# A change to a kernel

A Trainium2 kernel in raw Bass. Each change is traced through the code before it is run; then its result is given, and at the end why.

## The inputs

From the reference program:

~~~python
D_MODEL = 1024
BATCH = 1
SEQ = 256
DEPTH = 2
DEC_BATCH = 8
DEC_SEQ = 4
PAST_LEN = 1024
PAGE_SIZE = 128
N_MIXERS = 2
N_ATTN_LAYERS = (DEPTH + 1) // 2
N_SGU_LAYERS = DEPTH // 2
N_HEADS = 8
QK_NOPE = 128
QK_ROPE = 64
V_HEAD = 128
Q_LORA = 384
KV_LORA = 256
ROPE_THETA = 10000.0
SOFTMAX_SCALE = (QK_NOPE + QK_ROPE) ** -0.5
QUERY_BLOCK = 128
SGU_CHUNK = 128
SGU_HALF = 3 * D_MODEL
SGU_GROUPS = 8
SGU_GROUP_DIM = SGU_HALF // SGU_GROUPS
N_EXPERT_GROUPS = 4
EXPERTS_PER_GROUP = 8
N_EXPERTS = N_EXPERT_GROUPS * EXPERTS_PER_GROUP
TOP_K_EXPERTS = 2
EXPERT_HIDDEN = 256
PLE_DIM = 256
RMS_EPS = 1e-6
LN_EPS = 1e-5
NEG_INF = -1e30
kernel_name = 'hybrid_mla_chunkgmlp_hmoe_step'
~~~

## The kernel

This version passes the check below. Parts that the changes do not touch are left out, as marked.

~~~python
from contextlib import ExitStack
import numpy as np
import concourse.bass as bass
from concourse import mybir
FP = mybir.dt.float32
I32 = mybir.dt.int32
ACT = mybir.ActivationFunctionType
ALU = mybir.AluOpType
AX = mybir.AxisListType
P = 128
D, KD = 1024, 8
NP_, NS_ = 256, 32
T = NP_ + NS_
TOK = [(0, 128), (128, 128), (256, 32)]
H, DEC_B, DEC_S = 8, 8, 4
QL, KV, RO = 384, 256, 64
PAST, PAGE = 1024, 128
PAGES = PAST // PAGE
SCALE = (128 + 64) ** -0.5
FF, FT = 3072, 24
LAG, OUT_K = 7, 17
# ... lines 22 to 28 left out
SLOT, RING = 2048, 12
ROW_POS = [7, 8, 9, 10, 11, 3, 4, 5]
SIDE_AT = [8, 9, 10, 15, 16, 17]
ROW_AFTER = [0, 0, 0, 0, 0, 4, 5, 6]
S_IN, S_QB, S_UK, S_UV, S_O = 0, 3, 6, 7, 8
S_PROJ = [12, 149]
S_MOE = [13, 150]
S_GATE = [109, 246]
S_SGU, S_OUT = 113, 137
# ... lines 38 to 44 stand in the diff
B_IN, G_V, B_V = 61, 109, 133
N_PAR = 157
# ... lines 47 to 52 stand in the diff
QL_BANK = (6, 7, 4, 5)
def place_slots():
    side = {}
    for L in range(2):
        for n in range(90):
            if n % 18 in SIDE_AT:
                side[S_PROJ[L] + n] = RING + SIDE_AT.index(n % 18)
    table, held, uses, main = [], {}, {}, 0
    for s in range(N_SLOTS):
# ... lines 62 to 66 left out
        table.append((pos, uses[pos], held.get(pos)))
# ... lines 68 to 70 left out
def build(nc, io):
    with ExitStack() as ctx:
        program(nc, io, ctx)
def program(nc, io, ctx):
    made = {}
    def sem(name):
        if name not in made:
            made[name] = ctx.enter_context(nc.semaphore(name))
        return made[name]
    def sb(name, shape, dt=FP):
        return ctx.enter_context(nc.sbuf_tensor(name + "_sb", shape, dt))
    ring_t = sb("ring", [P, RING * SLOT])
    h_t = sb("h", [P, KD, T])
    hn_t = sb("hn", [P, KD, T])
    const = sb("const", [P, N_CONST])
    par = sb("par", [P, N_PAR])
    w_r = sb("w_r", [P, 2, KD, G + NE])
    b_r = sb("b_r", [P, 2, G + NE])
    eps = sb("eps", [P, 3])
    pT = sb("std_rstd", [P, 2, T])
    std_t, rstd_t = pT[:, 0, :], pT[:, 1, :]
    ptab = sb("ptab", [1, DEC_B * PAGES], I32)
    cnt_i = sb("cnt_i", [P, 2], I32)
    tv = sb("tv", [P, 2, 3, 4])
    SCR = 21400
    scr = sb("scr", [P, SCR])
    ps = ctx.enter_context(nc.psum_tensor("ps", [P, 8, 512], FP))
    ident, ones = const[:, C_ID:C_ID + P], const[:, C_ONE:C_ONE + P]
    class Area:
        def __init__(self):
            self.at = 0
        def take(self, n, parts=P):
            a = scr[0:parts, self.at:self.at + n]
            self.at += n
            assert self.at <= SCR, self.at
            return a
# ... lines 107 to 137 left out
    M = Area()
# ... lines 139 to 148 left out
    M.at = FT * T
    sq_sum = scr[:, M.at:M.at + 3 * P]
    sq_in = scr[:, M.at + 3 * P:M.at + 3 * P + 2 * T].rearrange("p (b t) -> p b t", b=2)
    lgs = scr[0:G + NE, M.at + 3 * P + 2 * T:M.at + 6 * P + 2 * T]
    y_sb = M.take(2 * D).rearrange("p (b n) -> p b n", b=2)
# ... lines 154 to 158 left out
    row = M.take(6).rearrange("p (k t) -> p k t", k=2)
# ... lines 160 to 167 left out
    big0 = M.at
    assert big0 + 5 * SLOT <= SCR
    M.at = SCR - 5 * SLOT
    big = M.take(5 * SLOT)
    hn_tok = big[:, 0:3 * D].rearrange("p (t n) -> p t n", t=3)
    tail_gu = big[:, 0:4 * SLOT].rearrange("p (s n) -> p s n", s=4)
    tail_dn = [big[:, 4 * SLOT:5 * SLOT], hn_t[:, :, :].rearrange("p k t -> p (k t)")[:, 0:SLOT]]
    y_none = sg.rearrange("p b t -> p (b t)")[:, 0:D]
    side_slot = [big[:, 2 * SLOT:3 * SLOT], big[:, 3 * SLOT:4 * SLOT], big[:, 4 * SLOT:5 * SLOT],
                 hn_t[:, :, :].rearrange("p k t -> p (k t)")[:, 0:SLOT], big[:, 0:SLOT], big[:, SLOT:2 * SLOT]]
    y12 = big[:, 0:6 * D].rearrange("p (k t n) -> p k t n", k=2, t=3)
    R = Area()
    R.at = SCR - 5 * SLOT + 3 * D
# ... lines 181 to 193 left out
    mk = R.take(6).rearrange("p (k t) -> p k t", k=2)
    ik = R.take(6).rearrange("p (k t) -> p k t", k=2)
    dx = R.take(15)
    ex = R.take(15)
    gs = R.take(3)
    den = R.take(3)
    t192 = R.take(6 * NE).rearrange("p (k t e) -> p k t e", k=2, t=3)
# ... lines 201 to 208 stand in the diff
    mv = U.take(6).rearrange("p (t v) -> p t v", t=3)
# ... lines 210 to 220 stand in the diff
        pos = SLOT_AT[s][0]
        if pos >= RING:
            return side_slot[pos - RING][:, at:at + n]
        assert pos * SLOT + at + n <= RING * SLOT
        return ring_t[:, pos * SLOT + at:pos * SLOT + at + n]
    def full(s):
        pos, n, _ = SLOT_AT[s]
# ... lines 228 to 232 left out
    def owe(n):
        owed[0] += n
    def free_with(ins):
        if owed[0]:
            ins.then_inc(sem("slot_free"), owed[0])
            owed[0] = 0
        return ins
    def wait_slots(pe, s0, s1):
        for s in range(s0, s1):
            pe.wait_ge(*full(s))
    def key_full(chunk):
        return sem(f"late_keys{chunk}") if chunk in (5, 7) else sem(f"key_full{chunk % 4}")
    def load_keys(engine, chunk):
# ... lines 246 to 250 left out
        for b in range(4):
            for pg in range(2):
                at = (chunk // 4 * 4 + b) * PAGES + 2 * (chunk % 4) + pg
                page = engine.value_load(ptab[0:1, at:at + 1], min_val=0, max_val=io["n_phys"] - 1)
                engine.dma_start(key_buf[u][:, b, pg, :],
                                 io["key_pages"][bass.ds(page, 1)].rearrange("a p n -> (a p) n")
# ... lines 257 to 259 left out
    def _(sp):
        stream = io["stream"]
        def load_slot(s):
# ... lines 263 to 265 left out
            n = 512 if s == S_QB + 2 else SLOT
            sp.dma_start(ring(s, 0, n), stream[s][:, 0:n]).then_inc(full(s)[0], 16)
        sp.dma_start(h_t[:, :, :], io["x"]).then_inc(sem("x_in"), 16)
        sp.dma_start(ring(S_IN, 0, D), stream[S_IN][:, 0:D]).then_inc(sem("half_in"), 16)
        sp.dma_start(ring(S_IN, D, D), stream[S_IN][:, D:2 * D]).then_inc(full(S_IN)[0], 16)
        sp.dma_start(const[:, :], io["const"]).then_inc(sem("const_in"), 16)
        load_slot(S_IN + 1)
        sp.dma_start(aconst, io["aconst"]).then_inc(sem("aconst_in"), 16)
# ... lines 274 to 282 left out
        for s in range(RING, N_SLOTS):
            if s == RING + ROW_POS[5]:
                sp.wait_ge(sem("rows_free"), 8)
            for L in range(2):
                if s == S_PROJ[L] + SIDE_AT[0]:
                    if L == 0:
                        sp.wait_ge(sem("key_free"), 8)
                    else:
                        sp.wait_ge(sem("g_sb"), FT)
                        sp.wait_ge(sem("vs_ps"), 1)
# ... lines 293 to 302 left out
        for k in range(1, KD, 2):
            sp.wait_ge(sem("y_p"), k // 2 + 1)
            sp.dma_start(io["y_out"][:, k, :], hn_t[:, k, :]).then_inc(sem("out"), 16)
    @block.gpsimd
    def _(pool):
        def moe(L):
            pool.wait_ge(sem("h_sum"), 8 * H_STAGE[f"ffn{L}"] + KD)
# ... lines 310 to 395 left out
        for c in range(8):
            if ROW_AFTER[c]:
                pool.wait_ge(sem("slot_free"), ROW_AFTER[c])
            for b in range(4):
                for pg in range(2):
                    at = (4 * (c // 4) + b) * PAGES + 2 * (c % 4) + pg
# ... lines 402 to 410 left out
        for k in range(1, KD, 2):
            pool.wait_ge(sem("h_gain"), 8 * H_STAGE["fin"] + k + 1)
            pool.tensor_tensor(hn_t[:, k, :], hn_t[:, k, :], rstd_t[:, :], ALU.mult).then_inc(sem("y_p"), 1)
    @block.scalar
    def _(act):
        def square(src, dst):
            nc.scalar.activation(dst, src, ACT.Square).then_inc(sem("sq"), 1)
        def root(n, feats):
            act.wait_ge(sem("ss_ps"), n)
            nc.scalar.activation(std_t[:, :], bank(7, T), ACT.Sqrt, bias=eps[:, 0:1],
                                 scale=1.0 / feats).then_inc(sem("std"), 1)
        def square_h(name, k):
            act.wait_ge(sem("h_upd"), 8 * H_STAGE[name] + k + 1)
            if k >= 2:
                act.wait_ge(sem("h_sum"), 8 * H_STAGE[name] + k - 1)
            nc.scalar.activation(sq_in[:, k % 2, :], h_t[:, k, :], ACT.Square).then_inc(sem("h_sq"), 1)
        def root_h(name):
            act.wait_ge(sem("h_ss"), H_STAGE[name] + 1)
            nc.scalar.activation(std_t[:, :], bank(7, T), ACT.Sqrt, bias=eps[:, 0:1],
                                 scale=1.0 / D).then_inc(sem("h_std"), 1)
        act.dma_start(par[:, :], io["par"]).then_inc(sem("par_in"), 16)
        act.dma_start(ptab[:, :], io["ptab"]).then_inc(sem("par_in"), 16)
# ... lines 433 to 446 left out
        act.dma_start(io["ckv_out"], ckvT[:, :, :]).then_inc(sem("out"), 16)
        act.wait_ge(sem("kr_ckv"), 1)
        for a in range(2):
            act.dma_start(io["kr_out"][32 * a:32 * a + 32], kz[64 * a:64 * a + 32, 0, :]).then_inc(sem("out"), 16)
# ... lines 451 to 454 left out
        nc.scalar.activation(ckt[0:NS_, 2, :], ps[0:NS_, 7, 0:KV], ACT.Copy).then_inc(sem("ckt"), 1)
        act.dma_start(w_r[:, :, :, :], io["w_r"]).then_inc(sem("wr_in"), 16)
        act.dma_start(b_r[:, :, :], io["b_r"]).then_inc(sem("wr_in"), 16)
# ... lines 458 to 461 left out
        def exp_prompt(h):
# ... lines 463 to 466 left out
            nc.scalar.activation(p_p[:, u, 0:128], s_p[:, u, 0:128], ACT.Exp, bias=nmx[:, u, 0:1],
                                 scale=SCALE, accum_out=lsum[:, u, 0:1])
            nc.scalar.activation(p_p[:, u, 128:384], s_p[:, u, 128:384], ACT.Exp, bias=nmx[:, u, 1:2],
                                 scale=SCALE, accum_out=lsum[:, u, 1:2]).then_inc(sem("exp"), 1)
# ... lines 471 to 473 left out
        def exp_sample(r):
            act.wait_ge(sem("s_nmax"), r + 1)
            nc.scalar.activation(p_s[:, 0:PAST].rearrange("p (b n) -> p b n", b=2), ps[:, 4:6, :], ACT.Exp, bias=s_nmx,
                                 scale=SCALE, accum_out=s_l[:, 0:1])
# ... lines 478 to 498 left out
        def moe(L):
# ... lines 500 to 502 left out
            def copy_rows(half):
                for t, (t0, tn) in enumerate(TOK):
                    act.wait_ge(sem("hr_ps"), 2 * L + half + 1)
                    nc.scalar.activation(hn_tok[0:tn, t, 512 * half:512 * half + 512], ps[0:tn, 4 + t, :], ACT.Copy
                                         ).then_inc(sem("hr_a"), 1)
            for k in range(KD):
# ... lines 509 to 511 left out
                if k == 0:
                    act.dma_start(pT[:, :, :], io["p"][:, L]).then_inc(sem("pT_in"), 16)
# ... lines 514 to 517 left out
            act.wait_ge(sem("h_ss"), H_STAGE[ffn] + 1)
            nc.scalar.activation(tok_std, ps[:, 0, 0:3], ACT.Sqrt, bias=eps[:, 0:1], scale=1.0 / D).then_inc(sem("h_std"), 1)
            copy_rows(1)
            act.wait_ge(sem("hr_a"), 6 * L + 6)
            for t, (t0, tn) in enumerate(TOK):
                act.dma_start(hn_rows[L][t0:t0 + tn, :], hn_tok[0:tn, t, :]).then_inc(sem("hn_rows"), 16)
# ... lines 524 to 534 left out
            def silu(n, b, g):
                act.wait_ge(sem(f"h_ps{L}"), n)
                nc.scalar.activation(sil, ps[:, 2 + b, 0:FH], ACT.Silu, scale=g[:, 1:2]).then_inc(sem(f"sil{L}"), 1)
# ... lines 538 to 540 left out
            def copy_y(n, b, g):
                act.wait_ge(sem(f"y_ps{L}"), n)
                nc.scalar.activation(y_sb[:, b, 0:512], bank(5), ACT.Copy, scale=g[:, 0:1]).then_inc(sem(f"y_sb{L}"), 1)
            nc.scalar.activation(eps[:, 2:3], eps[:, 0:1], ACT.Silu)
# ... lines 545 to 567 left out
            nc.scalar.activation(eps[:, 2:3], eps[:, 0:1], ACT.Sqrt)
            for k in range(KD):
                square_h(ple, k)
                if L == 0 and k == 3:
                    act.wait_ge(sem("y_none"), 16)
                    for name, dst in (("ws", wsT), ("wss", wsS), ("bs", bs)):
                        act.dma_start(dst, io[name]).then_inc(sem("ws_in"), 16)
            root_h(ple)
            for m in range(KD):
                act.wait_ge(sem("pg_z"), 8 * L + m + 1)
# ... lines 578 to 596 stand in the diff
        act.dma_start(io["vs_out"], vsT).then_inc(sem("out"), 16)
        moe(1)
        for k in range(0, KD, 2):
            act.wait_ge(sem("y_d"), k // 2 + 1)
            act.dma_start(io["y_out"][:, k, :], hn_t[:, k, :]).then_inc(sem("out"), 16)
        act.wait_ge(sem("out"), 16 * (4 + KD))
    @block.vector
    def _(dve):
        done = [0]
        def link(ins):
            done[0] += 1
            ins.then_inc(sem("dve_step"), 1)
            dve.wait_ge(sem("dve_step"), done[0])
        def bc(a, shape):
            return a.to_broadcast(shape)
        def ffn_scales(L):
            if L == 0:
                dve.wait_ge(sem("wr_in"), 32)
                for j in range(2):
                    g0 = G_FFN[j]
                    nc.vector.tensor_tensor(w_r[:, j], w_r[:, j], bc(par[:, g0:g0 + KD].unsqueeze(2), [P, KD, G + NE]), ALU.mult
                                            ).then_inc(sem("scales"), 1)
                nc.vector.tensor_copy(tv[:, :, :, 0:2].rearrange("p k t v -> p t k v"),
                                      const[:, C_TV:C_TV + 12].rearrange("p (t k v) -> p t k v", t=3, k=2)).then_inc(sem("scales"), 1)
            nc.vector.memset(lgs[:, T:3 * P], 0.0).then_inc(sem("scales"), 1)
            nc.vector.memset(sq_sum[:, T:3 * P], 0.0).then_inc(sem("scales"), 1)
        def add_h(k, what):
            nc.vector.tensor_tensor(h_t[:, k, :], h_t[:, k, :], what, ALU.add).then_inc(sem("h_upd"), 1)
        def gain(name, k, dst, g0):
            nc.vector.tensor_scalar(dst[:, k, :], h_t[:, k, :], par[:, g0 + k:g0 + k + 1], None, ALU.mult
                                    ).then_inc(sem("h_gain"), 1)
        def sum_sq(name, k):
            dve.wait_ge(sem("h_sq"), 8 * H_STAGE[name] + k + 1)
            if k == 0:
                nc.vector.tensor_copy(sq_sum[:, 0:T], sq_in[:, 0, :]).then_inc(sem("h_sum"), 1)
            else:
                nc.vector.tensor_tensor(sq_sum[:, 0:T], sq_sum[:, 0:T], sq_in[:, k % 2, :], ALU.add
                                        ).then_inc(sem("h_sum"), 1)
            dve.wait_ge(sem("h_sum"), 8 * H_STAGE[name] + k + 1)
        def rstd(name):
            dve.wait_ge(sem("h_std"), H_STAGE[name] + 1)
            nc.vector.reciprocal(rstd_t[:, :], std_t[:, :]).then_inc(sem("h_rstd"), 1)
            dve.wait_ge(sem("h_rstd"), H_RSTD[name] + 1)
        nc.vector.memset(eps[:, 0:1], 1e-6).then_inc(sem("eps_hx"), 1)
        nc.vector.memset(eps[:, 1:2], 1e-5).then_inc(sem("eps_hx"), 1)
# ... lines 642 to 649 left out
        nc.vector.tensor_tensor(sq_x[:, 0, :], sq_x[:, 0, :], sq_x[:, 1, :], ALU.add).then_inc(sem("x_sum"), 1)
# ... lines 651 to 665 left out
        for e in range(2):
            ins = nc.vector.scalar_tensor_tensor(out=kz[:, e, :], in0=rt[:, 0, :], scalar=const[:, C_MK + e:C_MK + e + 1],
                                                 in1=rstd_t[:, :], op0=ALU.mult, op1=ALU.mult)
        link(ins)
        for a in range(2):
            ins = nc.vector.tensor_copy(krn[32 * a:32 * a + 32, :], kz[64 * a:64 * a + 32, 0, NP_:T])
        ins.then_inc(sem("kr_ckv"), 1)
# ... lines 673 to 685 left out
        def take_q(tile):
            kind, n = tile
# ... lines 688 to 690 left out
            else:
                turn_rope(bank(4 + n % 2, T))
                nc.vector.tensor_tensor(qr[:, n, :], rt[:, 0, :], rt[:, 1, :], ALU.add).then_inc(sem("q_sb"), 1)
# ... lines 694 to 696 left out
        for a in (cos, sin):
            ins = nc.vector.tensor_tensor(a, a, rstd_t[:, :], ALU.mult)
# ... lines 699 to 705 left out
        def max_prompt(h):
            u = h % 2
            dve.wait_ge(sem("sc_ps"), h + 1)
            nc.vector.tensor_tensor(s_p[:, u, :], bank(u, 384), aconst[:, C_MSK:C_MSK + 384], ALU.add).then_inc(sem("masked"), 1)
# ... lines 710 to 719 left out
        def take_prompt(h):
            dve.wait_ge(sem("pv_ps"), h + 1)
            nc.vector.tensor_copy(ql[:, h, :, 0:NP_], ps[:, 3, :].rearrange("p (c t) -> p c t", c=2)).then_inc(sem("ol"), 1)
# ... lines 723 to 734 left out
        def take_pts(r):
            dve.wait_ge(sem("s_pt_ps"), r + 1)
            nc.vector.tensor_copy(pt_s[:, 4:8, :].rearrange("p g r -> p (g r)"), bank(5)).then_inc(sem("s_pt"), 1)
            nc.vector.tensor_copy(pt_s[0:NS_, 8, :], ps[0:NS_, 6, 0:P]).then_inc(sem("s_pt"), 1)
# ... lines 739 to 755 left out
        for c in range(2):
            nc.vector.tensor_copy(qs[:, c].rearrange("p b (h s) -> p b h s", h=H),
                                  ql[:, :, c, NP_:T].rearrange("p h (b s) -> p b h s", b=DEC_B)).then_inc(sem("qs"), 1)
# ... lines 759 to 804 left out
        def moe(L):
            ffn, ple = f"ffn{L}", f"ple{L}"
            dve.wait_ge(sem("h_std"), H_STAGE[ffn] + 1)
# ... lines 808 to 828 left out
            nc.vector.tensor_tensor(sel, ek[:, 0], ek[:, 1], ALU.add).then_inc(sem("sel_tv"), 1)
            nc.vector.tensor_tensor(dx[:, 12:15], mk[:, 1, :], mk[:, 0, :], ALU.subtract).then_inc(sem("sel_tv"), 1)
            link(nc.vector.scalar_tensor_tensor(out=row0, in0=ik, scalar=float(WIN), in1=bc(const[:, C_INV:C_INV + 3].unsqueeze(1), [P, 2, 3]), op0=ALU.mult, op1=ALU.add))
            link(nc.vector.scalar_tensor_tensor(out=row0, in0=bc(gid.unsqueeze(1), [P, 2, 3]), scalar=float(WIN * EPG), in1=row0, op0=ALU.mult, op1=ALU.add))
            nc.vector.tensor_copy(tv[:, :, :, 3], bc(tok_rstd.unsqueeze(1), [P, 2, 3])).then_inc(sem("sel_tv"), 1)
# ... lines 834 to 840 left out
            nc.vector.tensor_copy(tv[NS_:2 * NS_, 0, 2, 0:2], tv[0:NS_, 1, 2, 0:2]).then_inc(sem("sel_tv"), 1)
# ... lines 842 to 853 left out
            def members(n_row):
# ... lines 855 to 858 left out
                nc.vector.tensor_scalar(row, row, -float(P), None, ALU.add).then_inc(sem(f"member{L}"), 1)
            def take_list(col, g, n):
                dve.wait_ge(sem(f"list_ps{L}"), n)
                nc.vector.tensor_copy(g, ps[:, 7, 2:4])
                nc.vector.tensor_scalar(col, ps[:, 7, 0:2], OOB, None, ALU.add).then_inc(sem(f"slots{L}"), 1)
# ... lines 864 to 866 left out
            def both(n):
# ... lines 868 to 870 left out
                nc.vector.tensor_tensor(m01[:, 0:2, :], member[:, 0:2, :], member[:, 3:5, :], ALU.add).then_inc(sem("m01"), 1)
# ... lines 872 to 891 left out
            link(nc.vector.tensor_tensor(row_tail, rk, over, ALU.add))
            for j in range(2, PASSES):
                link(nc.vector.tensor_scalar(over, rk, float(WIN * j), float(WIN * NE - WIN), ALU.is_ge, ALU.mult))
                link(nc.vector.tensor_tensor(row_tail, row_tail, over, ALU.add))
            link(nc.vector.tensor_tensor(row_tail, row_tail, row0, ALU.add))
# ... lines 897 to 912 left out
            with dve.If(most > WIN):
                nc.vector.tensor_scalar(row, row_tail, -float(P * PAIRS), None, ALU.add).then_inc(sem(f"member{L}"), 1)
# ... lines 915 to 917 left out
                nc.vector.tensor_scalar(row, row, -float(P), None, ALU.add).then_inc(sem(f"member{L}"), 1)
                with dve.Fori(PAIRS, PASSES * PAIRS) as i:
# ... lines 920 to 925 left out
                    nc.vector.tensor_scalar(row, row, -float(P), None, ALU.add).then_inc(sem(f"member{L}"), 1)
# ... lines 927 to 930 left out
            for k in range(KD):
                dve.wait_ge(sem("h_part"), 8 + 16 * L + k + 1)
                add_h(k, bank(k % 4, T))
                dve.wait_ge(sem("h_upd"), 8 * H_STAGE[ple] + k + 1)
                gain(ple, k, hgp, G_PLE[L])
                if k >= 1:
                    sum_sq(ple, k - 1)
            sum_sq(ple, KD - 1)
            rstd(ple)
# ... lines 940 to 952 stand in the diff
                    sum_sq(nxt, m - 1)
                dve.wait_ge(sem("pg_sig"), 8 * L + m + 1)
                link(nc.vector.tensor_tensor(sg[:, m % 4, :], sg[:, m % 4, :], prj[:, m, :], ALU.mult))
                add_h(m, sg[:, m % 4, :])
                dve.wait_ge(sem("h_upd"), 8 * H_STAGE[nxt] + m + 1)
                gain(nxt, m, hn_t, g_nxt)
            sum_sq(nxt, KD - 1)
# ... lines 960 to 998 stand in the diff
                ins = nc.vector.scalar_tensor_tensor(out=tm[:, c0:c0 + cn], in0=rs[:, g, r0:r0 + cn], scalar=bv,
                                                     in1=bs[:, g, r0:r0 + cn], op0=ALU.mult, op1=ALU.add)
# ... lines 1001 to 1007 stand in the diff
        link(nc.vector.tensor_tensor(vsT, vps, bc(par[:, G_V:G_V + FT].unsqueeze(2), [P, FT, NS_]), ALU.mult))
        nc.vector.tensor_tensor(vsT, vsT, bc(par[:, B_V:B_V + FT].unsqueeze(2), [P, FT, NS_]), ALU.add).then_inc(sem("vs"), 1)
        dve.wait_ge(sem("h_part"), 17)
        ffn_scales(1)
        for m in range(KD):
            dve.wait_ge(sem("h_part"), 16 + m + 1)
            add_h(m, bank((m + 1) % 4, T))
            dve.wait_ge(sem("h_upd"), 24 + m + 1)
            if m < KD - 1:
                gain("ffn1", m, hn_t, G_FFN[1])
# ... lines 1018 to 1020 left out
        gain("ffn1", KD - 1, hn_t, G_FFN[1])
        dve.wait_ge(sem("out"), 64)
        moe(1)
        for k in range(0, KD, 2):
            nc.vector.tensor_tensor(hn_t[:, k, :], hn_t[:, k, :], rstd_t[:, :], ALU.mult).then_inc(sem("y_d"), 1)
    @block.tensor
    def _(pe):
        mm = nc.tensor.matmul
        def keep_busy(b, n):
            for _ in range(n):
                mm(bank(b), ident, const[:, 0:512], start=True, stop=True)
        def a_tile(m):
# ... lines 1033 to 1036 left out
            for k in range(KD):
                if m == 0:
                    pe.wait_ge(sem("eps_hx"), k + 3)
                last = mm(bank(m, T), ring(S_IN, m * D + k * P, P), hn_t[:, k, :], start=(k == 0), stop=(k == KD - 1))
                if k == 0:
                    free_with(last)
            last.then_inc(sem("a_ps"), 1)
            if m % 2 == 1:
                owe(1)
        def squares(sq, n, n_sq):
            for k in range(n):
                pe.wait_ge(sem("sq"), n_sq + k + 1)
                last = mm(bank(7, T), ones, sq[:, k, :], start=(k == 0), stop=(k == n - 1))
# ... lines 1050 to 1053 left out
        mm(bank(7, T), ones, sq_x[:, 0, :], start=True, stop=True).then_inc(sem("ss_ps"), 1)
# ... lines 1055 to 1061 left out
        def q_tile(tile):
            kind, n = tile
# ... lines 1064 to 1088 left out
        for t, (t0, tn) in enumerate(TOK):
# ... lines 1090 to 1149 left out
        def s_turn(r):
# ... lines 1151 to 1155 left out
            nc.tensor.transpose(ps[0:NS_, 6, 0:P], p_s[:, PAST:PAST + NS_], ident).then_inc(sem("s_pt_ps"), 1)
# ... lines 1157 to 1216 left out
        def logits(L, k):
            pe.wait_ge(sem("scales"), 2)
            pe.wait_ge(sem("h_upd"), 8 * H_STAGE[f"ffn{L}"] + k + 1)
# ... lines 1220 to 1224 left out
        def turn_rows(L, k):
            pe.wait_ge(sem("h_gain"), 8 * H_STAGE[f"ffn{L}"] + k + 1)
# ... lines 1227 to 1247 left out
        def moe(L):
# ... lines 1249 to 1253 left out
            pe.wait_ge(sem("h_sum"), 8 * H_STAGE[ffn] + KD)
# ... lines 1255 to 1287 left out
            mm(ps[:, 1, 172:204], ones, sel[:, 0, :], start=False, stop=True).then_inc(sem("rank_ps"), 1)
# ... lines 1289 to 1365 left out
            free_with(pe.drain())
# ... lines 1367 to 1388 left out
            def gate_part(m, k):
                s = S_GATE[L] + m // 2
                last = mm(bank(PLE_BANK[m % 4], T), ring(s, (m % 2) * D + k * P, P), hgp[:, k, :], start=(k == 0), stop=(k == KD - 1))
                if k == 0:
                    free_with(last)
# ... lines 1394 to 1399 left out
            def combine(k):
                if k >= 4:
                    pe.wait_ge(sem("h_upd"), 8 * H_STAGE[ple] + k - 3)
                for t, (t0, tn) in enumerate(TOK):
                    for a in range(2):
                        mm(ps[:, k % 4, t0:t0 + tn], y12[0:tn, a, t, k * P:(k + 1) * P], ident[0:tn, 0:tn],
                           start=(t == 0 and a == 0), stop=False, is_transpose=True)
                mm(bank(k % 4, T), y_sb[:, 1, k * P:(k + 1) * P], oh_last, start=False, stop=True).then_inc(sem("h_part"), 1)
# ... lines 1408 to 1410 left out
            for k in range(KD):
                pe.wait_ge(sem("h_gain"), 8 * H_STAGE[ple] + k + 1)
# ... lines 1413 to 1416 left out
            for m in range(1, KD):
                if m % 2 == 0:
                    wait_slots(pe, S_GATE[L] + m // 2, S_GATE[L] + m // 2 + 1)
                if m >= 4:
                    pe.wait_ge(sem("pg_z"), 8 * L + m - 3)
                for k in range(KD):
                    last = gate_part(m, k)
                last.then_inc(sem("pg_ps"), 1)
                if m == 2 and L == 0:
                    pe.wait_ge(sem("ws_rs"), 2)
# ... lines 1427 to 1434 stand in the diff
                    owe(1)
        def sum_norm(nxt):
            pe.wait_ge(sem("h_std"), H_STAGE[nxt])
# ... lines 1438 to 1465 stand in the diff
            if t >= 2:
                pe.wait_ge(sem("g_sb"), t - 1)
# ... lines 1468 to 1485 stand in the diff
            for k in range(k0, k1):
                s = S_OUT + at // 16
                if at % 16 == 0:
                    wait_slots(pe, s, s + 1)
                if m == 0:
                    pe.wait_ge(sem("g_sb"), k + 1)
                last = mm(bank((m + 1) % 4, T), ring(s, (at % 16) * P, P), uT[:, k, :], start=(k == 0), stop=(k == FT - 1))
                free_with(last)
                if at % 16 == 15:
                    owe(1)
                at += 1
            return last, at
        at = 0
# ... lines 1499 to 1509 stand in the diff
                pe.wait_ge(sem("h_upd"), 24 + m - 3)
            last, at = out_part(m, OUT_K if m < 4 else 0, FT, at)
            last.then_inc(sem("h_part"), 1)
            if m >= 2:
                logits(1, m - 2)
                turn_rows(1, m - 2)
        moe(1)
        sum_norm("fin")
def _tiles(w, cols):
    k = w.shape[0] // P
    return np.concatenate([w[:, c].reshape(k, P, -1).transpose(1, 0, 2).reshape(P, -1) for c in cols], 1)
def _slots(a):
    return a.reshape(P, -1, SLOT).transpose(1, 0, 2)
def _stream(i):
    cols = lambda n: [slice(c, c + P) for c in range(0, n, P)]
# ... lines 1525 to 1527 left out
    parts = [_slots(_tiles(w_in, [slice(c, c + P) for c in range(QL, a, P)] + [r1 + r1 + r2 + r2] + cols(QL)))]
    q = [slice(192 * h, 192 * h + 128) for h in range(H)]
    for p in range(H // 2):
        q.append([192 * (2 * p + e) + 128 + 32 * half + f for half in range(2) for e in range(2) for f in range(32)])
    w = _tiles(w_qb, q)
    parts.append(_slots(np.concatenate([w, np.zeros((P, 3 * SLOT - w.shape[1]), np.float32)], 1)))
    parts.append(_slots(i["mla_w_uk"][0].transpose(2, 1, 0).reshape(P, -1)))
    parts.append(_slots(i["mla_w_uv"][0].reshape(2, P, -1).transpose(1, 0, 2).reshape(P, -1)))
    parts.append(_slots(_tiles(i["mla_w_o"][0], cols(D))))
    for L in range(2):
        parts.append(_slots(_tiles(i["ple_w_proj"][L], cols(D))))
        gu = np.concatenate([i["moe_w_gate"][L], i["moe_w_up"][L]], 2).reshape(NE, KD, P, 2 * FH)
        gu = gu.transpose(0, 2, 1, 3).reshape(PAIRS, 2, P, 2, SLOT).transpose(0, 3, 1, 2, 4).reshape(PAIRS, 4, P, SLOT)
        dn = i["moe_w_down"][L].reshape(PAIRS, 2, 2, P, D).transpose(0, 2, 3, 1, 4).reshape(PAIRS, 2, P, SLOT)
        parts.append(np.concatenate([gu, dn], 1).reshape(PAIRS * 6, P, SLOT))
# ... lines 1543 to 1549 stand in the diff
            parts.append(_slots(np.concatenate(first + rest, 1)))
    return np.concatenate(parts, 0)
def _constants():
    c, ac = np.zeros((P, N_CONST), np.float32), np.zeros((P, N_ACONST), np.float32)
    r, q = np.arange(P)[:, None], np.arange(P)[None, :]
    c[:, C_ID:C_ID + P] = np.eye(P)
    c[:, C_ONE:C_ONE + P] = 1
    for at in (0, 2 * P):
        ac[:, C_MSK + at:C_MSK + at + P] = np.where(q <= r, 0, NEG)
    rb, rs_, key = r // 32, r % DEC_S, np.arange(NS_)[None, :]
    for rnd in range(2):
        ok = (key // DEC_S == 4 * rnd + rb) & (key % DEC_S <= rs_)
# ... lines 1562 to 1568 stand in the diff
    ac[:, C_COS:C_COS + T] = np.cos(ang)
    ac[:, C_SIN:C_SIN + T] = np.sin(ang) * np.where(np.arange(P) < 64, 1, -1)[:, None]
    c[:, C_IOTA:C_IOTA + P] = np.arange(P)
    c[NS_:, C_INV + 2] = 1e6
    for e in range(2):
        c[:, C_MK + e] = np.arange(P) % 64 // 32 == e
    for t in range(3):
        for k in range(2):
            c[:, C_TV + 4 * t + 2 * k] = P * t + np.arange(P) - OOB
            c[:, C_TV + 4 * t + 2 * k + 1] = k * T + P * t + np.arange(P) - OOB
    return c, ac
def _params(i):
    col = lambda v: v.reshape(-1, P).T
    return np.concatenate([col(v) for v in (
        i["g_mix"][0], i["g_mix"][1], i["g_ffn"][0], i["g_ffn"][1], i["g_ple"][0], i["g_ple"][1], i["g_final"],
        i["mla_g_q"][0], i["mla_g_kv"][0], i["sgu_b_in"][0], i["sgu_g_v"][0], i["sgu_b_v"][0])], 1)
def kernel(**inputs):
    import concourse.bacc as bacc
    from concourse.bass_utils import run_bass_kernel_spmd
    i = {k: np.asarray(v) for k, v in inputs.items()}
    feat = lambda a: a.T.reshape(-1, P, a.shape[0]).transpose(1, 0, 2)
    tok = lambda p, s: np.concatenate([p.reshape(NP_, -1), s.reshape(NS_, -1)], 0)
    ckv, kr = i["cache_ckv"][0], i["cache_krope"][0]
    n_phys = ckv.shape[0]
    key_pages = np.zeros((n_phys, P, 384), np.float32)
# ... lines 1594 to 1599 stand in the diff
        "stream": _stream(i),
        "x": feat(tok(i["x_prompt"], i["x_sample"])),
        "p": np.stack([feat(tok(i["p_prompt"][L], i["p_sample"][L])) for L in range(2)], 1),
        "key_pages": key_pages,
        "row_pages": ckv,
        "ptab": i["page_table"].reshape(1, -1).astype(np.int32),
        "par": _params(i),
        "const": _constants()[0],
        "aconst": _constants()[1],
# ... lines 1609 to 1615 stand in the diff
    nc = bacc.Bacc("TRN2", target_bir_lowering=False, num_devices=1)
    io = {k: nc.dram_tensor(k, v.shape, mybir.dt.from_np(v.dtype), kind="ExternalInput").ap() for k, v in arrays.items()}
    outs = {"y_out": (P, KD, T), "ckv_out": (P, 2, T), "kr_out": (RO, T), "vs_out": (P, FT, NS_)}
    for k, shape in outs.items():
        io[k] = nc.dram_tensor(k, shape, FP, kind="ExternalOutput").ap()
    io["hn_rows"] = [nc.dram_tensor(f"hn_rows{L}", (T, D), FP).ap() for L in range(2)]
    io["y_rows"] = [nc.dram_tensor(f"y_rows{L}", (2 * T, D), FP).ap() for L in range(2)]
    io["n_phys"] = n_phys
    build(nc, io)
    got = run_bass_kernel_spmd(nc, [arrays], core_ids=[0]).results[0]
    rows = lambda a: a.transpose(2, 1, 0).reshape(a.shape[2], -1)
    y, c, v = rows(got["y_out"]), rows(got["ckv_out"]), rows(got["vs_out"])
    r = got["kr_out"].T
    new = (1, DEC_B, DEC_S, -1)
    return (y[:NP_].reshape(1, NP_, D), y[NP_:].reshape(DEC_B, DEC_S, D),
            c[:NP_].reshape(1, 1, NP_, KV), r[:NP_].reshape(1, 1, NP_, RO),
            c[NP_:].reshape(new), r[NP_:].reshape(new), v.reshape(new))
~~~

## The check

Each version is built for the chip and then run in the instruction-level simulator with its race detector on. The run must end, and the outputs must be finite and agree with the reference within bounds. A version can fail by a data race, a semaphore race, a deadlock, NaN or inf, wrong values, a read of memory that it has not written, or a refusal by the build. The simulator fills memory that was never written with NaN and refuses most reads of bytes that still belong to an earlier tile.

## Change 1, to the kernel above

~~~diff
--- before.py
+++ after.py
@@ -38,7 +38,8 @@
 N_SLOTS = 250
 C_ID, C_ONE, C_LT, C_WM, C_WSM, C_IOTA, C_INV, C_TV = 0, 128, 256, 384, 512, 544, 672, 675
 C_MK = 687
-N_CONST = 689
+C_AVG = 689
+N_CONST = 817
 C_MSK, C_SMSK, C_COS, C_SIN = 0, 384, 448, 736
 N_ACONST = 1024
 G_MIX, G_FFN, G_PLE, G_FIN, G_Q, G_KV = [0, 8], [16, 24], [32, 40], 48, 56, 59
@@ -47,6 +48,10 @@
 Q_SEQ = [("n", 0), ("n", 1), ("n", 2), ("n", 3), ("r", 0), ("n", 4), ("r", 1), ("n", 5), ("r", 2), ("n", 6), ("r", 3), ("n", 7)]
 Q_AT = {tile: n + 1 for n, tile in enumerate(Q_SEQ)}
 NEXT = ["mix1", "fin"]
+VC = 6
+V_UNITS = [u for p in range(VC // 2) for u in (("p", 2 * p, 0), ("p", 2 * p, 1), ("p", 2 * p + 1, 0), ("p", 2 * p + 1, 1), ("s", p, 0))]
+V_AT = {u: n + 1 for n, u in enumerate(V_UNITS)}
+NV = len(V_UNITS)
 H_STAGE = {"ffn0": 0, "ple0": 1, "mix1": 2, "ffn1": 3, "ple1": 4, "fin": 5}
 H_RSTD = {"ple0": 0, "mix1": 1, "ple1": 2, "fin": 3}
 PLE_BANK = (4, 5, 6, 0)
@@ -201,8 +206,11 @@
     assert R.at <= SCR - 5 * SLOT + 2 * SLOT
     U = Area()
     uT = U.take(FT * T).rearrange("p (f t) -> p f t", f=FT)
-    v_tok = U.take(3 * FF).rearrange("p (t f) -> p t f", t=3)
-    vT = U.take(2 * T).rearrange("p (b t) -> p b t", b=2)
+    v_tok = U.take(2 * FF).rearrange("p (t f) -> p t f", t=2)
+    v_s = U.take(FF // 4)
+    toks = U.take(3)
+    tokr = U.take(3)
+    es = U.take(2)
     tm = U.take(T)
     sr = U.take(T)
     bst = U.take(3 * 36)
@@ -210,11 +218,21 @@
     vst = U.take(6).rearrange("p (t v) -> p t v", t=3)
     U.at = max(U.at, SCR - 5 * SLOT + 6 * D)
     wsT = U.take(G * 2 * P).rearrange("p (g r) -> p g r", g=8)
-    wsS = U.take(8 * NS_, NS_).rearrange("p (g r) -> p g r", g=8)
+    wsS = U.take(8 * NS_).rearrange("p (g r) -> p g r", g=8)
     rs = U.take(8 * 160).rearrange("p (g r) -> p g r", g=8)
     bs = U.take(8 * 160).rearrange("p (g r) -> p g r", g=8)
+    b_bc = scr[:, KD * T:KD * T + FF + FF // 4]
     vsT = v_tok[:, 0, 2 * D:2 * D + FT * NS_].rearrange("p (f t) -> p f t", f=FT)
     hn_rows, y_rows = io["hn_rows"], io["y_rows"]
+    def v_at(unit):
+        kind, a, t = unit
+        return v_tok[:, t, 512 * a:512 * a + 512] if kind == "p" else v_s[:, 256 * a:256 * a + 256]
+    def v_bank(unit):
+        kind, a, t = unit
+        return ps[:, (2 * a + t + 1) % 4, :] if kind == "p" else ps[:, 4 + a % 2, 0:256]
+    def v_rows(t):
+        j, n = t % 8 // 2, t // 8 * 256 + t % 2 * P
+        return 32 * j, v_s[32 * j:32 * j + 32, n:n + P]
     def bank(b, n=512):
         return ps[:, b, 0:n]
     def ring(s, at, n):
@@ -578,19 +596,20 @@
                 nc.scalar.activation(sg[:, m % 4, :], sg[:, m % 4, :], ACT.Sigmoid).then_inc(sem("pg_sig"), 1)
                 if m >= 1:
                     square_h(NEXT[L], m - 1)
+            if L == 0:
+                act.dma_start(b_bc, io["b_v"]).then_inc(sem("ws_in"), 16)
             square_h(NEXT[L], KD - 1)
             root_h(NEXT[L])
         moe(0)
-        for t in range(FT):
-            act.wait_ge(sem("z_r"), t + 1)
-            nc.scalar.activation(vT[:, t % 2, :], vT[:, t % 2, :], ACT.Gelu_apprx_tanh,
-                                 bias=par[:, B_IN + FT + t:B_IN + FT + t + 1]).then_inc(sem("z_sb"), 1)
+        nc.scalar.activation(toks, ps[:, 6, 0:3], ACT.Sqrt, bias=eps[:, 0:1], scale=1.0 / D).then_inc(sem("v_std"), 1)
+        for unit in V_UNITS:
+            act.wait_ge(sem("z_r"), V_AT[unit])
+            nc.scalar.activation(v_at(unit), v_at(unit), ACT.Gelu_apprx_tanh).then_inc(sem("v_sb"), 1)
         for t in range(FT):
             if t == 3:
-                act.wait_ge(sem("v_mv"), 3)
-                nc.scalar.activation(vst[:, 0:2, 0:1], mv[:, 0:2, 1:2], ACT.Sqrt, bias=eps[:, 1:2]).then_inc(sem("v_std"), 1)
-                nc.scalar.activation(vst[0:NS_, 2, 0:1], mv[0:NS_, 2, 1:2], ACT.Sqrt, bias=eps[0:NS_, 1:2]).then_inc(sem("v_std"), 1)
-            act.wait_ge(sem("z_r"), FT + t + 1)
+                act.wait_ge(sem("v_mv"), 2)
+                nc.scalar.activation(vst[:, :, 0], mv[:, :, 1], ACT.Sqrt, bias=eps[:, 1:2]).then_inc(sem("v_std"), 1)
+            act.wait_ge(sem("z_r"), NV + t + 1)
             nc.scalar.activation(uT[:, t, :], uT[:, t, :], ACT.Gelu_apprx_tanh,
                                  bias=par[:, B_IN + t:B_IN + t + 1]).then_inc(sem("z_sb"), 1)
         act.wait_ge(sem("vs"), 1)
@@ -940,13 +959,13 @@
             if L == 0:
                 dve.wait_ge(sem("ws_in"), 48)
                 nc.vector.tensor_tensor(wsT, wsT, bc(const[:, C_WM:C_WM + P].unsqueeze(1), [P, 8, P]), ALU.mult).then_inc(sem("ws_rs"), 1)
-                nc.vector.tensor_tensor(wsS, wsS, bc(const[0:NS_, C_WSM:C_WSM + NS_].unsqueeze(1), [NS_, 8, NS_]), ALU.mult).then_inc(sem("ws_rs"), 1)
+                nc.vector.tensor_tensor(wsS, wsS, bc(const[:, C_WSM:C_WSM + NS_].unsqueeze(1), [P, 8, NS_]), ALU.mult).then_inc(sem("ws_rs"), 1)
             nxt, g_nxt = NEXT[L], G_MIX[1] if L == 0 else G_FIN
             for m in range(KD):
                 dve.wait_ge(sem("pg_ps"), 8 * L + m + 1)
                 nc.vector.tensor_tensor(sg[:, m % 4, :], bank(PLE_BANK[m % 4], T), rstd_t[:, :], ALU.mult).then_inc(sem("pg_z"), 1)
                 if m == 4 and L == 0:
-                    dve.wait_ge(sem("rs_ps"), 1)
+                    dve.wait_ge(sem("rs_es_ps"), 1)
                     nc.vector.tensor_copy(rs[:, :, 0:P], ps[:, 1:3, :].rearrange("p b (g r) -> p (b g) r", g=4)).then_inc(sem("ws_rs"), 1)
                     nc.vector.tensor_copy(rs[:, :, P:160], ps[:, 3, 0:256].rearrange("p (g r) -> p g r", g=8)).then_inc(sem("ws_rs"), 1)
                 if m >= 1:
@@ -960,39 +979,51 @@
             rstd(nxt)
         moe(0)
         def z_scale(i, dst):
-            dve.wait_ge(sem("z_ps"), i + 1)
+            dve.wait_ge(sem("z_ps"), NV + i + 1)
             nc.vector.tensor_tensor(dst, bank((i + 1) % 4, T), rstd_t[:, :], ALU.mult).then_inc(sem("z_r"), 1)
-        def v_take(t):
-            dve.wait_ge(sem("vt_ps"), t + 1)
-            nc.vector.tensor_copy(v_tok[:, 0:2, t * P:(t + 1) * P], ps[:, 4 + t % 2, 0:256].rearrange("p (t f) -> p t f", t=2)).then_inc(sem("v_sb"), 1)
-            nc.vector.tensor_copy(v_tok[0:NS_, 2, t * P:(t + 1) * P], ps[0:NS_, 4 + t % 2, 256:384]).then_inc(sem("v_sb"), 1)
-        for t in range(FT):
-            if t >= 2:
-                dve.wait_ge(sem("vt_ps"), t - 1)
-            z_scale(t, vT[:, t % 2, :])
-            if t >= 1:
-                v_take(t - 1)
-        z_scale(FT, uT[:, 0, :])
-        v_take(FT - 1)
-        dve.wait_ge(sem("v_sb"), 2 * FT)
-        link(nc.vector.memset(vst[:, :, :], 1.0))
-        for t, (t0, tn) in enumerate(TOK):
-            for c in range(6):
-                ins = nc.vector.bn_stats(bst[0:tn, 36 * t + 6 * c:36 * t + 6 * c + 6], v_tok[0:tn, t, 512 * c:512 * c + 512])
-            link(ins)
-            nc.vector.bn_aggr(mv[0:tn, t, :], bst[0:tn, 36 * t:36 * t + 36]).then_inc(sem("v_mv"), 1)
-            z_scale(FT + 1 + t, uT[:, 1 + t, :])
+        def v_take(unit):
+            kind, a, t = unit
+            dve.wait_ge(sem("z_ps"), V_AT[unit])
+            bias, s1 = (b_bc[:, 512 * a:512 * a + 512], t) if kind == "p" else (b_bc[:, FF + 256 * a:FF + 256 * a + 256], 2)
+            nc.vector.scalar_tensor_tensor(out=v_at(unit), in0=v_bank(unit), scalar=tokr[:, s1:s1 + 1], in1=bias,
+                                           op0=ALU.mult, op1=ALU.add).then_inc(sem("z_r"), 1)
+        def v_stats(unit):
+            kind, a, t = unit
+            dve.wait_ge(sem("v_sb"), V_AT[unit])
+            at = 36 * t + 6 * a if kind == "p" else 72 + 6 * a
+            return nc.vector.bn_stats(bst[:, at:at + 6], v_at(unit))
+        dve.wait_ge(sem("v_std"), 1)
+        link(nc.vector.reciprocal(tokr, toks))
+        dve.wait_ge(sem("ws_in"), 64)
+        for n, unit in enumerate(V_UNITS):
+            v_take(unit)
+            if n >= 2:
+                v_stats(V_UNITS[n - 2])
+        v_stats(V_UNITS[-2])
+        z_scale(0, uT[:, 0, :])
+        link(v_stats(V_UNITS[-1]))
+        link(nc.vector.bn_aggr(es, bst[:, 72:90]))
+        nc.vector.scalar_tensor_tensor(out=es[:, 1:2], in0=es[:, 0:1], scalar=es[:, 0:1], in1=es[:, 1:2],
+                                       op0=ALU.mult, op1=ALU.add).then_inc(sem("v_mv"), 1)
+        for t in range(2):
+            nc.vector.bn_aggr(mv[:, t, :], bst[:, 36 * t:36 * t + 36])
+        dve.wait_ge(sem("rs_es_ps"), 2)
+        link(nc.vector.tensor_copy(mv[:, 2, 0:1], ps[:, 6, 8:9]))
+        link(nc.vector.tensor_tensor(es[:, 0:1], mv[:, 2, 0:1], mv[:, 2, 0:1], ALU.mult))
+        nc.vector.tensor_tensor(mv[:, 2, 1:2], ps[:, 6, 9:10], es[:, 0:1], ALU.subtract).then_inc(sem("v_mv"), 1)
+        for t in range(1, 4):
+            z_scale(t, uT[:, t, :])
         dve.wait_ge(sem("v_std"), 2)
         link(nc.vector.reciprocal(vst[:, :, 1], vst[:, :, 0]))
-        for t, (t0, tn) in enumerate(TOK):
-            nc.vector.tensor_scalar(v_tok[0:tn, t, :], v_tok[0:tn, t, :], mv[0:tn, t, 0:1], vst[0:tn, t, 1:2],
-                                    ALU.subtract, ALU.mult).then_inc(sem("v_n"), 1)
-            z_scale(FT + 4 + t, uT[:, 4 + t, :])
+        for t in range(3):
+            dst = v_tok[:, t, :] if t < 2 else v_s
+            nc.vector.tensor_scalar(dst, dst, mv[:, t, 0:1], vst[:, t, 1:2], ALU.subtract, ALU.mult).then_inc(sem("v_n"), 1)
+            z_scale(4 + t, uT[:, 4 + t, :])
         for t in range(FT):
             g = t // 3
             gv, bv = par[:, G_V + t:G_V + t + 1], par[:, B_V + t:B_V + t + 1]
             if t + LAG < FT:
-                z_scale(FT + t + LAG, uT[:, t + LAG, :])
+                z_scale(t + LAG, uT[:, t + LAG, :])
             if t:
                 dve.wait_ge(sem("g_sb"), t)
             for c0, cn, r0 in ((0, P, 0), (P, P, 0), (2 * P, NS_, P)):
@@ -1001,7 +1032,7 @@
             link(ins)
             dve.wait_ge(sem("sp_ps"), t + 1)
             link(nc.vector.scalar_tensor_tensor(out=sr, in0=bank(6 + t % 2, T), scalar=gv, in1=tm, op0=ALU.mult, op1=ALU.add))
-            dve.wait_ge(sem("z_sb"), FT + t + 1)
+            dve.wait_ge(sem("z_sb"), t + 1)
             nc.vector.tensor_tensor(uT[:, t, :], uT[:, t, :], sr, ALU.mult).then_inc(sem("g_sb"), 1)
         dve.wait_ge(sem("vs_ps"), 1)
         vps = ps[:, 4:6, :].rearrange("p b n -> p (b n)")[:, 0:FT * NS_].rearrange("p (f t) -> p f t", t=NS_)
@@ -1427,8 +1458,8 @@
                     for g in range(8):
                         mm(ps[:, 1 + g // 4, (g % 4) * P:(g % 4) * P + P], ones, wsT[:, g, :], start=True, stop=True)
                     for g in range(8):
-                        last = mm(ps[:, 3, 32 * g:32 * g + 32], ones[0:NS_, :], wsS[:, g, :], start=True, stop=True)
-                    last.then_inc(sem("rs_ps"), 1)
+                        last = mm(ps[:, 3, 32 * g:32 * g + 32], ones[0:NS_, :], wsS[0:NS_, g, :], start=True, stop=True)
+                    last.then_inc(sem("rs_es_ps"), 1)
                 if m == 1:
                     sum_norm(ple)
                 if m % 2 == 1:
@@ -1438,28 +1469,50 @@
             pe.wait_ge(sem("h_sum"), 8 * H_STAGE[nxt] + KD)
             mm(bank(7, T), ones, sq_sum[:, 0:T], start=True, stop=True).then_inc(sem("h_ss"), 1)
         moe(0)
+        def v_unit(unit):
+            kind, a, t = unit
+            last_use = (("p", a - 2, t) if kind == "p" else ("s", a - 2, 0))
+            if last_use in V_AT:
+                pe.wait_ge(sem("z_r"), V_AT[last_use])
+            for k in range(KD):
+                if kind == "p":
+                    s = S_SGU + 2 * a + k // 4
+                    if t == 0 and k % 4 == 0:
+                        wait_slots(pe, s, s + 1)
+                    if unit == V_UNITS[0]:
+                        pe.wait_ge(sem("h_gain"), 8 * H_STAGE["mix1"] + k + 1)
+                    last = mm(v_bank(unit), hn_t[:, k, P * t:P * t + P], ring(s, k % 4 * 512, 512), start=(k == 0), stop=(k == KD - 1))
+                    if k == 0:
+                        free_with(last)
+                else:
+                    for j in range(4):
+                        s = S_SGU + 2 * (2 * a + j // 2) + k // 4
+                        last = mm(ps[32 * j:32 * j + 32, 4 + a % 2, 0:256], hn_t[:, k, NP_:T],
+                                  ring(s, k % 4 * 512 + j % 2 * 256, 256), start=(k == 0), stop=(k == KD - 1))
+            last.then_inc(sem("z_ps"), 1)
+            if kind == "s":
+                owe(4)
+        def tok_norm():
+            pe.wait_ge(sem("h_sum"), 8 * H_STAGE["mix1"] + KD)
+            for t in range(2):
+                mm(ps[:, 6, t:t + 1], sq_sum[:, P * t:P * t + P], ones[:, 0:1], start=True, stop=True)
+            for j in range(4):
+                mm(ps[32 * j:32 * j + 32, 6, 2:3], sq_sum[:, NP_:T], ones[:, 0:1], start=True, stop=True)
         def z_tile(i):
-            s = S_SGU + i // 2
+            s = S_SGU + 2 * VC + i // 2
             if i % 2 == 0:
                 wait_slots(pe, s, s + 1)
             if i >= 4:
-                pe.wait_ge(sem("z_r"), i - 3)
+                pe.wait_ge(sem("z_r"), NV + i - 3)
+            else:
+                pe.wait_ge(sem("z_r"), NV - 1)
             for k in range(KD):
-                if i == 0:
-                    pe.wait_ge(sem("h_gain"), 8 * H_STAGE["mix1"] + k + 1)
                 last = mm(bank((i + 1) % 4, T), ring(s, (i % 2) * D + k * P, P), hn_t[:, k, :], start=(k == 0), stop=(k == KD - 1))
                 if k == 0:
                     free_with(last)
             last.then_inc(sem("z_ps"), 1)
             if i % 2 == 1:
                 owe(1)
-        def v_turn(t):
-            pe.wait_ge(sem("z_sb"), t + 1)
-            if t >= 2:
-                pe.wait_ge(sem("v_sb"), 2 * (t - 1))
-            for j, (t0, tn) in enumerate(TOK):
-                last = nc.tensor.transpose(ps[0:tn, 4 + t % 2, j * P:j * P + P], vT[:, t % 2, t0:t0 + tn], ident)
-            last.then_inc(sem("vt_ps"), 1)
         def mix(t):
             if t == 0:
                 pe.wait_ge(sem("v_n"), 3)
@@ -1468,18 +1521,19 @@
             fs = slice(t * P, (t + 1) * P)
             for j in range(2):
                 mm(ps[:, 6 + t % 2, j * P:(j + 1) * P], v_tok[:, j, fs], wsT[:, t // 3, :], start=True, stop=True)
-            mm(ps[:, 6 + t % 2, NP_:T], v_tok[0:NS_, 2, fs], wsS[:, t // 3, :], start=True, stop=True).then_inc(sem("sp_ps"), 1)
+            r0, rows = v_rows(t)
+            mm(ps[:, 6 + t % 2, NP_:T], rows, wsS[r0:r0 + 32, t // 3, :], start=True, stop=True).then_inc(sem("sp_ps"), 1)
         pe.wait_ge(sem("ws_rs"), 4)
+        for unit in V_UNITS:
+            v_unit(unit)
+            if unit == V_UNITS[0]:
+                tok_norm()
+                sum_norm("mix1")
         for t in range(FT):
             z_tile(t)
-            if t == 0:
-                sum_norm("mix1")
-            if t >= 1:
-                v_turn(t - 1)
-        for t in range(FT):
-            z_tile(FT + t)
-            if t == 0:
-                v_turn(FT - 1)
+            if t == 1:
+                pe.wait_ge(sem("v_mv"), 1)
+                mm(ps[:, 6, 8:10], const[:, C_AVG:C_AVG + P], es, start=True, stop=True).then_inc(sem("rs_es_ps"), 1)
             if t >= LAG:
                 mix(t - LAG)
         def out_part(m, k0, k1, at):
@@ -1499,11 +1553,11 @@
         for m in range(4):
             for t in range(OUT_K + 2 * m, min(OUT_K + 2 * m + 2, FT)):
                 mix(t)
-            pe.wait_ge(sem("z_r"), 2 * FT - 3 + m)
+            pe.wait_ge(sem("z_r"), NV + FT - 3 + m)
             _, at = out_part(m, 0, OUT_K, at)
-        pe.wait_ge(sem("v_sb"), 2 * FT)
         for t in range(FT):
-            last = nc.tensor.transpose(ps[:, 4 + t // 16, (t % 16) * NS_:(t % 16) * NS_ + NS_], v_tok[0:NS_, 2, t * P:(t + 1) * P], ident[0:NS_, 0:NS_])
+            r0, rows = v_rows(t)
+            last = nc.tensor.transpose(ps[:, 4 + t // 16, (t % 16) * NS_:(t % 16) * NS_ + NS_], rows, ident[r0:r0 + 32, r0:r0 + 32])
         last.then_inc(sem("vs_ps"), 1)
         for m in range(KD):
             if m >= 4:
@@ -1543,7 +1597,8 @@
         parts.append(_slots(_tiles(i["ple_w_gate"][L], cols(D))))
         if L == 0:
             w = i["sgu_w_in"][0]
-            parts.append(_slots(_tiles(w, [slice(FF + c, FF + c + P) for c in range(0, FF, P)] + cols(FF))))
+            v = w[:, FF:].reshape(2, 4, P, VC, 512).transpose(3, 0, 2, 1, 4).reshape(2 * VC, P, SLOT)
+            parts.append(np.concatenate([v, _slots(_tiles(w, cols(FF)))], 0))
             w = i["sgu_w_out"][0].reshape(FT, P, KD, P)
             first = [w[k, :, m] for m in range(4) for k in range(OUT_K)]
             rest = [w[k, :, m] for m in range(KD) for k in range(OUT_K if m < 4 else 0, FT)]
@@ -1562,7 +1617,9 @@
         ac[:, C_SMSK + NS_ * rnd:C_SMSK + NS_ * (rnd + 1)] = np.where(ok, 0, NEG)
     c[:, C_LT:C_LT + P] = r < q
     c[:, C_WM:C_WM + P] = r <= q
-    c[0:NS_, C_WSM:C_WSM + NS_] = ((r // DEC_S == q // DEC_S) & (r % DEC_S <= q % DEC_S))[0:NS_, 0:NS_]
+    rr = r % NS_
+    c[:, C_WSM:C_WSM + NS_] = ((rr // DEC_S == q // DEC_S) & (rr % DEC_S <= q % DEC_S))[:, 0:NS_]
+    c[:, C_AVG:C_AVG + P] = np.where(rr == q % NS_, 0.25, 0)
     pos = np.concatenate([np.arange(NP_), np.tile(PAST + np.arange(DEC_S), DEC_B)]).astype(np.float32)
     inv = (1.0 / (np.float32(10000.0) ** (np.arange(0, RO, 2, dtype=np.float32) / np.float32(RO)))).astype(np.float32)
     ang = (pos[None, :] * inv[np.arange(P) % 32][:, None]).astype(np.float32)
@@ -1594,6 +1651,8 @@
     key_pages[:, :, 0:256] = ckv.transpose(0, 2, 1).reshape(n_phys, 2, P, PAGE).transpose(0, 2, 1, 3).reshape(n_phys, P, 256)
     key_pages[:, 0:RO, 256:384] = kr.transpose(0, 2, 1)
     w_s, b_s = i["sgu_w_s"][0], i["sgu_b_s"][0]
+    b_v = i["sgu_b_in"][0][FF:]
+    b_v4 = np.repeat(b_v.reshape(VC // 2, 4, 256).transpose(1, 0, 2).reshape(4, -1), NS_, 0)
     w_r = np.concatenate([i["moe_w_rg"], i["moe_w_re"]], 2)
     b_r = np.concatenate([i["moe_b_rg"], i["moe_b_re"]], 1)
     arrays = {
@@ -1609,7 +1668,8 @@
         "w_r": w_r.reshape(2, KD, P, G + NE).transpose(2, 0, 1, 3),
         "b_r": np.broadcast_to(b_r, (P, 2, G + NE)),
         "ws": w_s.transpose(2, 0, 1),
-        "wss": np.tile(w_s[:, :DEC_S, :DEC_S].transpose(2, 0, 1), (DEC_B, 1, DEC_B)),
+        "wss": np.tile(w_s[:, :DEC_S, :DEC_S].transpose(2, 0, 1), (4 * DEC_B, 1, DEC_B)),
+        "b_v": np.concatenate([np.broadcast_to(b_v, (P, FF)), b_v4], 1),
         "bs": np.broadcast_to(np.concatenate([b_s, np.tile(b_s[:, :DEC_S], (1, DEC_B))], 1), (P, 8, 160)),
     }
     arrays = {k: np.ascontiguousarray(v) for k, v in arrays.items()}
~~~

### Trace

1. Hunks in order.
- Constants: `C_AVG = 689`, `N_CONST = 817`; new `VC = 6`, `V_UNITS`, `V_AT`, `NV`.
- Scratch: `v_tok` shrinks to two token tiles; new `v_s`, `toks`, `tokr`, `es`; `wsS` goes to 128 partitions; `b_bc` is laid over the `uT` range; helpers `v_at`, `v_bank`, `v_rows`.
- ACT: loads `b_v` on `ws_in`, computes `toks` on `v_std`, 15 gelus on `v_sb`, then 24 on `z_sb`.
- DVE: masks `wsS` on P partitions; `rs_ps` becomes `rs_es_ps`; `v_take`, `v_stats`, the cross-partition merge and `z_scale` are renumbered.
- PE: `v_unit`, `tok_norm`, new `z_tile` waits, the averaging matmul, `mix` and the vs transposes through `v_rows`.
- Host: V weight layout, `C_WSM`, `C_AVG`, `b_v`, `wss`.

2. Space. U holds 6912 + 6144 + 768 + 3 + 3 + 2 + 288 + 288 + 108 + 6 + 6 = 14528. `U.at` then becomes 21400 - 10240 + 6144 = 17304; adding 1024 + 256 + 1280 + 1280 gives 21144, under 21400. The printed SBUF tensors in bytes: ring 98304, h and hn 18432, const 3268, par 628, w_r 2304, b_r 288, eps 12, pT 2304, ptab 256, cnt_i 8, tv 96, scr 85600. The sum is 211500 against about 208 KiB. It fits by about 1300, which leaves room for small padding.

3. Units. There are 5 per pair and 3 pairs, so `NV` = 15. `V_AT` puts s units at 5, 10, 15. Banks for p units: (0,0) uses 1, (0,1) uses 2, (1,0) uses 3, (1,1) uses 0, and a=2 returns to 1. `v_unit` for ("p",2,0) waits `z_r` >= 1, the DVE read of that bank. s units use banks 4, 5, 4, and s2 waits `z_r` >= 5. The first uses follow `h_gain` of mix1, which DVE issues after reading all the gate banks, and `ws_rs` 4 covers the reads of banks 1 to 3.

4. Do the four interleaved s accumulations destroy each other? Output `ps[32 * j:32 * j + 32, 4 + a % 2, 0:256]` puts each in its own quadrant. The Trainium skill's PSUM page says a first matmul clears bits only in the bank times the quadrants it writes. The groups are therefore independent.

5. Weights. Host rows split as (k//4, k%4, p) and columns as (a, 512), transposed to slot 2a + k//4 at offset k%4*512, which is exactly `ring(s, k % 4 * 512, 512)`. s unit p, group j reads a = 2p + j//2, columns j%2*256: feature 1024p + 256j. `v_rows(9)`: j = 0, n = 256 + 128 = 384, giving feature 1024 + 128 = 9*128. `b_v4` repeats the same grouping 32 times.

6. Slots. Each s unit owes 4; 3 x 4 = 12 V slots. z uses S_SGU + 12 through +23, so S_OUT = 113 + 24 = 137 holds. The debt is attached to the next k == 0 matmul, after all s reads. Slot release cannot starve, with four slots needed at once in a ring of 12.

7. Token norm. `sq_sum` occupies 6912..7296, and `v_at(("p",0,0))` writes 6912..7424. Can DVE overwrite it before PE reads it? DVE waits `v_std` 1; ACT gets there only after `root_h` saw `h_ss` 3, incremented by `sum_norm("mix1")` after `tok_norm`. Matmuls complete in program order, so both the PE read and the bank 6 data are ordered. The three columns of bank 6 cover all 128 partitions, so `toks` is wholly written; the j loop gives sample tokens in each 32-row group.

8. `ws_in`. The 48 wait happens before DVE produces `pg_z`; the `b_v` DMA is issued after the last sigmoid, which needs `pg_z` 8. It cannot contribute to the 48. The later wait is 64.

9. `b_bc` occupies 2304..6144 and is overwritten by `z_scale(8)` at the earliest (uT[8] starts at 2304). All `v_take` reads precede that on DVE, confirmed through `v_sb`. Is the DMA write itself safe? At issue, PE has finished `hgp` (`pg_ps` 8), but DVE may still be reading `prj[:, 7]` and `sg[:, 3]`. Their allocation lines are left out. A `prj` in 0..2304 would be disjoint, and the start at `KD * T` fits that, but it is not shown; `sg` is likewise unknown. This stays the open risk.

10. Statistics. Samples: bst 72..90 is three records, `bn_aggr` is linked, and es[:,1] becomes mean squared plus variance. PE waits `v_mv` 1, then averages the four groups with 0.25 where residues agree. DVE waits `rs_es_ps` 2, whose first increment came from the rs matmuls. It copies the mean, squares it into `es` after PE's read, and subtracts to get the variance. ACT waits `v_mv` 2 and writes all of vst[:, :, 0]; the later `v_std` 2 gates the reciprocal. Operands mix one PSUM input with SBUF, which is legal.

11. Circular wait? DVE: 15 takes, z_scale(0), v_mv 1. PE: z_tile(0) and z_tile(1) need `z_r` 14, then `v_mv` 1. DVE gets `rs_es_ps` 2, raises `v_mv` 2, runs z_scale(1..3); z_tile(2) and z_tile(3) need nothing more. ACT does u tiles 0..2, then the roots. z_tile(7) needs NV + 4, reached. mix(0) waits `v_n` 3, and z_scale(4..6) need z_tile(4..6), already issued. The last: z_tile(23) needs NV + 20. out_part m waits NV + 21 + m, the reader of z tile 20 + m in the same bank. No cycle.

12. Removed waits. `v_sb` 2*FT before the transposes guarded banks 4 and 5 and `v_tok`. Now `z_r` past NV covers the bank reads, and `v_n` 3 covers `v_s`. For moe(1) SP waits `g_sb` and `vs_ps`, which covers `v_s` inside `big`.

13. Row tiles. mix uses rows and `wsS` on the same 32j start, legal at 0/32/64/96. Its K=32 matmul shares row group j with the full-height matmuls before it. The vs transposes step through row tiles 0, 32, 64, 96 into one bank back to back (t=1 to t=2, for instance) with no wait. The PSUM page reports that different row tiles writing one bank and quadrant can collide on silicon. The columns are disjoint and the queue is one, so ordinary access tracking finds no overlap; whether the simulator flags it is not stated.

14. `wss` tiles to (128, 8, 32), `C_WSM` uses r % 32, and `ident[r0:r0+32, r0:r0+32]` is a true identity block. The values match.

15. Weighing: every printed dependency closes. The riskiest new access is the `b_bc` DMA; the line bounding it is the `pg_z` wait before the last sigmoid, plus the offset `KD * T`. The back-to-back row-tile transposes come second. The forecast is a pass, with a data race as the main alternative.

Verdict before the run: it passes the check (chance of passing: 66 in 100).

### Result

The version failed with a data race.

~~~text
PsumBankConflict: PSUM bank conflict (core 0): PE WRITE(ps) and the earlier PE WRITE(ps) both use PSUM bank 4, partitions 0-31, and nothing orders them: the earlier instruction is PE instruction #1872 and engine PE is only synchronized with PE instructions through #1830. PSUM collision: two Tensor Engine matmuls from different row tiles (stationary operands at SBUF partitions 0 and 32, tiling mode 32x128) write the same PSUM bank quadrant (partitions 0-127 and 0-127) without ordering. The PE array runs different row tiles of one tiling mode concurrently; on trn2 this is NRT error 1004 (PSUM_COLLISION) at 4 or more fp32 columns per matmul and silently wrong sums at 1-2 columns.
Prior Instruction I-8291 :  PE Matmult out=[dt.float32@ps_set+2080:[[4096, 128], [1, 32]]] in=[dt.float32@const_sb_set:[[817, 32], [1, 32]], dt.float32@scr_sb_set+13184:[[21400, 32], [1, 128]]] start_tensor_calc=True stop_tensor_calc=True is_transpose=True tile_size=(32, 128) tile_position=(0, 0) 
Current Instruction I-8292 :  PE Matmult out=[dt.float32@ps_set+2112:[[4096, 128], [1, 32]]] in=[dt.float32@const_sb_set+26176:[[817, 32], [1, 32]], dt.float32@scr_sb_set+697856:[[21400, 32], [1, 128]]] start_tensor_calc=True stop_tensor_calc=True is_transpose=True tile_size=(32, 128) tile_position=(32, 0) 
~~~

## Trying a fix

Step 13 found this. PE WRITE I-8291 (t=1, stationary at partition 0, bank 4) and I-8292 (t=2, partition 32) are its unordered vs transposes. Full-height matmuls with an identity column block remove row tiling; `mix` already separates reuse of each bank with `g_sb`.

~~~diff
--- before.py
+++ after.py
@@ -1557,6 +1557,6 @@
             _, at = out_part(m, 0, OUT_K, at)
         for t in range(FT):
-            r0, rows = v_rows(t)
-            last = nc.tensor.transpose(ps[:, 4 + t // 16, (t % 16) * NS_:(t % 16) * NS_ + NS_], rows, ident[r0:r0 + 32, r0:r0 + 32])
+            r0, n = t % 8 // 2 * 32, t // 8 * 256 + t % 2 * P
+            last = mm(ps[:, 4 + t // 16, (t % 16) * NS_:(t % 16) * NS_ + NS_], v_s[:, n:n + P], ident[:, r0:r0 + 32], start=True, stop=True)
         last.then_inc(sem("vs_ps"), 1)
         for m in range(KD):
~~~

Every vs write now uses all 128 rows, so no two differ in row tile. Column block r0 of the identity selects the same 32 sample rows; the other rows add zero, since `v_s` is wholly written and finite. Bank, columns, count and `vs_ps` are unchanged, and `v_n` 3 covers the wider read. The earlier PE work was reached without a message. What remains is a later fault in moe(1) or a value mismatch that this stop hid. Chance of passing: 87 in 100.

The patched version passed the check.

The run confirms that full-height matmuls with identity column blocks pass the check with the `vs_out` values in bounds; the patched version was not run on a chip. The patch cures the fault and adds no wait. It gives up the transpose's plain move: each value is now a sum over 128 rows, so it relies on a finite `v_s`. `mix` needed no mending: `if t >= 2:` waits on `g_sb` before a bank is reused.

## Why change 1 failed

The deciding rule is in the message and in the Trainium skill's PSUM page: different row tiles of one tiling mode may not write one bank and quadrant unordered. Queue order and disjoint columns do not supply that order. Before the change `v_tok[0:NS_, 2, ...]` kept all 24 transposes in a single row tile, which protected them.

A chip would be harmed too: at 4 or more fp32 columns the page records error 1004, and these write 32. This kernel was not run on one.

The trace in hindsight. Step 13 named the collision, then let it go with "The columns are disjoint and the queue is one" and "whether the simulator flags it is not stated". It weighed the case by overlapping addresses. The stated check does not say whether a PSUM bank conflict counts as a data race; the result shows that it does. The rule needed no such statement: the skill page makes the unit bank times quadrant. `v_rows` together with the unwaited loop over t was enough before the run. Step 15's "every printed dependency closes" is false for these transposes. It ranked them below the `b_bc` DMA, which the patched version keeps unchanged; no conflict was reported for it.

Step 3 is loose as well: `h_gain` for k = 0 is issued before DVE has read the later gate banks. The first unit is still safe because it writes bank 1, covered by `ws_rs` 4, and its k = 7 wait comes before any unit writes banks 4, 5 or 0.

To carry over. When a change starts the operands of matmuls or transposes with K below 128 at different partitions, so that they land in different row tiles, list the bank and quadrants that each one writes. Two row tiles of one tiling mode in the same bank and quadrant need ordering, even on one queue and with disjoint columns.
